# A change to a kernel

A Trainium2 kernel in raw Bass. Each change is traced through the code before it is run; then its result is given, and at the end why.

## The inputs

From the reference program:

~~~python
D_MODEL = 2048
BATCH = 1
SEQ = 256
DEPTH = 2
N_A = DEPTH // 2
N_B = DEPTH - N_A
A_QK_DIM = 128
A_V_DIM = 2 * A_QK_DIM
A_HEADS = D_MODEL // A_V_DIM
A_WIDTH = A_HEADS * A_V_DIM
B_HEAD_DIM = 128
B_HEADS = D_MODEL // B_HEAD_DIM
B_WIDTH = B_HEADS * B_HEAD_DIM
BLOCK = 128
NEG = -1e30
EPS = 1e-5
DN_ALPHA = (2.0 * DEPTH) ** 0.25
DN_BETA = (8.0 * DEPTH) ** -0.25
DEPTH_2 = 1
GRID_W = 64
CTX_LEN = 256
N_MIXERS = 2
S5_GROUP = 16
S5_GROUPS = D_MODEL // S5_GROUP
S5_STATE = 64
S5_DT_MIN = 0.001
S5_DT_MAX = 0.1
HG_HEADS = 16
HG_DK = D_MODEL // HG_HEADS
HG_DV = D_MODEL // HG_HEADS
HG_CHUNK = 32
MLP_HIDDEN = 4 * D_MODEL
NORM_EPS = 1e-6
_drawn_inputs = setup_inputs
def setup_inputs(seed=0):
    out = dict(first_inputs(seed))
    for name, value in second_inputs(seed + 1).items():
        if name != "x":
            out[name + "_2"] = value
    return out
def setup_inputs(seed=0):
    import zlib
    import numpy as np
    out = dict(_drawn_inputs(seed))
    spreads = {}
    factors = {'b_mod': 5.731,
     'a_lam_q1': 7.892,
     'a_lam_k1': 8.0,
     'a_lam_q2': 8.0,
     'a_lam_k2': 6.597,
     'a_subln_g': 25.873,
     'kv_b_mod': 8.0,
     'ctx_2': 83.456,
     'c_ctx_2': 158.848,
     'norm_mix_pre_2': 3.799,
     'norm_mix_post_2': 4.011,
     'norm_mlp_pre_2': 3.584,
     'norm_mlp_post_2': 4.133,
     's5_a_re_2': 200.0,
     's5_a_im_2': 3.732,
     's5_log_dt_2': 4.764,
     's5_b_re_2': 4.348,
     's5_b_im_2': 4.294,
     's5_c_re_2': 4.315,
     's5_c_im_2': 4.269}
    for name, (base, spread) in spreads.items():
        noise = np.random.default_rng([zlib.crc32(name.encode()), seed]).standard_normal(out[name].shape)
        drawn = base * np.exp(spread * noise) if base else spread * noise
        out[name] = __import__('jax').numpy.asarray(drawn.astype(out[name].dtype))
    for name, factor in factors.items():
        out[name] = (out[name] * factor).astype(out[name].dtype)
    return out
~~~

## The kernel

This version passes the check below. Parts that the changes do not touch are left out, as marked.

~~~python
import math
from contextlib import ExitStack
import concourse.bass as bass
from concourse import mybir
F32 = mybir.dt.float32
ALU = mybir.AluOpType
ACT = mybir.ActivationFunctionType
AX = mybir.AxisListType.X
MUL, ADD, SUB, MAX, MIN = ALU.mult, ALU.add, ALU.subtract, ALU.max, ALU.min
D = 2048
KT = 16
ALPHA = 4.0 ** 0.25
LAM_INIT = 0.8 - 0.6 * math.exp(-0.3 * 0)
QK_SCALE = 128.0 ** -0.5
GELU_C = math.sqrt(2.0 / math.pi)
NSLOT = 3
SLOTF = 4096
DOUBLINGS = 10
class Queue:
    def __init__(self, sem):
        self.sem, self.n, self.items, self.seen = sem, 0, [], {}
    def wait(self, *tokens):
        for tok in tokens:
            if tok is None:
                continue
            if not isinstance(tok[-1], int):
                self.wait(*tok)
                continue
            sem, val = tok
            if self.seen.get(id(sem), 0) < val:
                self.seen[id(sem)] = val
                self.items.append(lambda e, s=sem, v=val: e.wait_ge(s, v))
    def do(self, fn, *tokens, inc=True):
        self.wait(*tokens)
        if inc:
            self.n += 1
            self.items.append(lambda e, f=fn: f(e).then_inc(self.sem, 1))
        else:
            self.items.append(fn)
        return (self.sem, self.n)
    @property
    def t(self):
        return (self.sem, self.n)
    def run(self, e):
        for f in self.items:
            f(e)
def pipeline(n, stages):
    for t in range(n + len(stages) - 1):
        for s in range(len(stages) - 1, -1, -1):
            if 0 <= t - s < n:
                stages[s](t - s)
def build(nc, A, out):
    with ExitStack() as ctx:
        sem = lambda name: ctx.enter_context(nc.semaphore(name))
        P, V, S, G = (Queue(sem(n)) for n in ("s_pe", "s_dve", "s_act", "s_pool"))
        SP = Queue(sem("s_sp"))
        dma_count = {}
        def dma(q, dst, src, s, *tokens):
            q.wait(*tokens)
            dma_count[s] = dma_count.get(s, 0) + 16
            q.items.append(lambda e: e.dma_start(dst, src).then_inc(sems[s], 16))
            return (sems[s], dma_count[s])
        sems = {n: sem("d_" + n) for n in (
            ["rows", "x", "ctx", "lam", "sub", "b", "c", "ar", "ai", "dt", "hc", "ms", "cl0", "cl1", "kk", "out", "bc0", "bc1", "zf", "qkv", "sd"]
            + ["ringx"] + [f"st{i}" for i in range(4)] + ["at0", "at1", "at3", "p0", "p1", "p2", "p3", "x1"]
            + [f"ring{i}" for i in range(NSLOT)])}
        sb = lambda name, n: ctx.enter_context(nc.sbuf_tensor(name, [128, n], F32))
        ring = sb("ring", NSLOT * SLOTF)
        AR = sb("arena", 28672)
        LT = sb("LT", 2 * 128 * 17)
        L1, L2 = LT[:, 0:2304], LT[:, 2304:4352]
        MSB = sb("MSB", 2048)
        BBD = sb("BBD", 512)
        sm = sb("sm", 16 * 128)
        ident = sb("ident", 128)
        cols = sb("cols", 512)
        MODC = sb("MODC", 416)
        SF = sb("SF", 256 * 2)
        LR8 = sb("LR8", 256)
        LS8 = sb("LS8", 256)
        st = sb("st", 256)
        ACC = sb("ACC", 512)
        SUBG = sb("SUBG", 256)
        banks = [ctx.enter_context(nc.psum_tensor(f"bank{i}", [128, 512], F32)) for i in range(8)]
        m_state_d = nc.dram_tensor("m_state", [128, 128 * 256], F32).ap()
        cl_d = nc.dram_tensor("cl_out", [128, 128 * 256], F32).ap()
        proj_d = [nc.dram_tensor(f"proj{i}", [128, 4096], F32).ap() for i in range(4)]
        toep_d = nc.dram_tensor("toep", [8, 16, 128, 128], F32).ap()
        def reg(off, n):
            return AR[:, off:off + n]
        slots = [{"ap": ring[:, i * SLOTF:(i + 1) * SLOTF], "sem": f"ring{i}", "free": None} for i in range(NSLOT)]
        turn_of = {"n": 0}
        def next_slot():
            sl = slots[turn_of["n"] % len(slots)]
            turn_of["n"] += 1
            return sl
        def add_slot(ap, *tokens):
            k = turn_of["n"] % len(slots)
            slots[:] = slots[k:] + slots[:k]
            slots.insert(0, {"ap": ap, "sem": "ringx", "free": tokens})
            turn_of["n"] = 0
        def drop_slot():
            k = turn_of["n"] % len(slots)
            slots[:] = slots[k:] + slots[:k]
            turn_of["n"] = 0
            x_ = next(sl for sl in slots if sl["sem"] == "ringx")
            slots.remove(x_)
            return x_["free"]
        def load(src):
            sl = next_slot()
            n = 1
            for d_ in src.shape[1:]:
                n *= d_
            tv = sl["ap"][:, 0:n]
            if len(src.shape) == 3:
                tv = tv.rearrange("p (a b) -> p a b", a=src.shape[1])
            return sl, tv, dma(SP, tv, src, sl["sem"], sl["free"])
        def load_w(W, k0, n0, n=256):
            return load(W[k0:k0 + 2048, n0:n0 + n].rearrange("(k p) n -> p k n", p=128))
        def take(fn):
            return fn()
        def release(i, tok):
            i["free"] = tok
        bank_free = [None] * 8
        turn = {}
        def bank(group):
            k = turn.get(group, 0)
            turn[group] = k + 1
            i = group[k % len(group)]
            return i, banks[i], bank_free[i]
        GA = (0, 1, 2)
        GB = (3, 4)
        GC = (5, 6)
        def mm(o, l, r, start, stop, *w, inc=False):
            return P.do(lambda e: e.matmul(o, l, r, start=start, stop=stop, skip_group_check=True), *w, inc=inc)
        def tr(o, i, *w, inc=False, k=128):
            idn = ident[0:k, 0:k]
            return P.do(lambda e: e.transpose(o, i, idn), *w, inc=inc)
        def tt(q, o, a, b, op, *w):
            return q.do(lambda e: e.tensor_tensor(o, a, b, op), *w)
        def ts(q, o, a, s1, s2, o1, o2, *w):
            if s2 is None:
                return q.do(lambda e: e.tensor_scalar(o, a, s1, None, o1), *w)
            return q.do(lambda e: e.tensor_scalar(o, a, s1, s2, o1, o2), *w)
        def stt(o, a, s, b, o1, o2, *w):
            return V.do(lambda e: e.scalar_tensor_tensor(out=o, in0=a, scalar=s, in1=b, op0=o1, op1=o2), *w)
        def act(o, i, f, *w, **kw):
            return S.do(lambda e: e.activation(o, i, f, **kw), *w)
        def recip(o, a, *w):
            return V.do(lambda e: e.reciprocal(o, a), *w)
        def copy(q, o, a, *w):
            if q is S:
                return S.do(lambda e: e.copy(o, a), *w)
            return q.do(lambda e: e.tensor_copy(o, a), *w)
        def rsqrt(o, v, tmp, *w):
            a = act(tmp, v, ACT.Ln, *w)
            b = act(o, tmp, ACT.Exp, a, scale=-0.5)
            tt(V, tmp, o, o, MUL, b)
            tt(V, tmp, tmp, v, MUL, V.t)
            ts(V, tmp, tmp, -0.5, 1.5, MUL, ADD, V.t)
            return tt(V, o, o, tmp, MUL, V.t)
# ... lines 162 to 164 left out
        vecs = [("c", A["c"].rearrange("a (r n) -> (a r) n", n=128), 16),
# ... lines 166 to 171 left out
                ("npost", A["norm_mix_post_2"].rearrange("l (r n) -> (l r) n", n=128), 16),
                ("mpre", A["norm_mlp_pre_2"].rearrange("l (r n) -> (l r) n", n=128), 16),
                ("mpost", A["norm_mlp_post_2"].rearrange("l (r n) -> (l r) n", n=128), 16)]
        col = {}
        pos = 0
        rows_base = 0
        for name, src, n in vecs:
            col[name] = pos
            r = 0
            while r < n:
                tile, p0 = (pos + r) // 128, (pos + r) % 128
                m = min(n - r, 128 - p0)
                rows_tok = dma(SP, reg(rows_base + tile * 128, 128)[p0:p0 + m, :], src[r:r + m, :], "rows")
                r += m
            pos += n
# ... lines 187 to 195 left out
        for tile in range((ncol + 127) // 128):
            m = min(128, ncol - tile * 128)
            i, b, fr = bank(GA)
            t = tr(b[:, 0:m], reg(rows_base + tile * 128, 128)[0:m, :], rows_tok, id_tok, fr, inc=True, k=m)
            bank_free[i] = copy(V, cols[:, tile * 128:tile * 128 + m], b[:, 0:m], t)
        rows_read = P.t
        def C(name, a=0, n=16):
            return cols[:, col[name] + a:col[name] + a + n]
        cact = sm[:, 15 * 128:15 * 128 + 48]
        tmp = sm[:, 15 * 128 + 48:15 * 128 + 96]
        ts(V, tmp, C("c", 0, 48), -80.0, None, MAX, None, V.t)
        t = act(tmp, tmp, ACT.Exp, V.t, scale=-1.0)
        ts(V, tmp, tmp, 1.0, None, ADD, None, t)
        recip(tmp, tmp, V.t)
        cact_tok = tt(V, cact, tmp, C("c", 0, 48), MUL, V.t)
        cpair = cact[:, 16:48].rearrange("p (v k) -> p k v", v=2)
        MB0 = banks[7]
        m_off = {"m2": 0, "m2x": 96, "m0": 128, "kv": 176, "m1": 208}
        mod_tok = {}
        ones = sm[:, 14 * 128:14 * 128 + 1]
        ones_tok = V.do(lambda e: e.memset(ones, 1.0))
        acc_free = [None, None]
        wm, wm2 = A["w_mod"], A["w_mod_2"][0]
        groups = [("m0s", wm[0], "m0", 0, 32, "bm", 0), ("m2a", wm2, "m2", 0, 32, "bm2", 0),
                  ("m0g", wm[0], "m0", 32, 48, "bm", 0), ("m1s", wm[1], "m1", 0, 32, "bm", 48),
                  ("kv", A["kv_w_mod"], "kv", 0, 32, "bkv", 0), ("m1g", wm[1], "m1", 32, 48, "bm", 48), ("m2b", wm2, "m2", 32, 80, "bm2", 0),
                  ("m2c", wm2, "m2", 80, 96, "bm2", 0)]
        jobs = [(g, nt) for g in groups for nt in range(g[3], g[4], 2)]
        def mod(n=1, dve=False):
            for _ in range(n):
                mod_sums()
                if not jobs:
                    return
                (name, W, dst, nt0, nt1, bias, boff), nt = jobs.pop(0)
                base = m_off[dst]
                c0 = 0 if dst in ("m0", "m1") or dst == "kv" else 16
                i, w, tok = take(lambda: load_w(W, 0, 128 * nt))
                if name != "m2a" and dve:
                    h = mod.turn % 2
                    mod.turn += 1
                    a = mod.room[h]
                    ends = [None] * len(a)
                    for k in range(KT):
                        c_ = k % len(a)
                        if k < len(a):
                            ends[c_] = ts(V, a[c_], w[:, k, :], cact[:, c0 + k:c0 + k + 1], None, MUL, None, tok,
                                          acc_free[h], cact_tok)
                        else:
                            ends[c_] = stt(a[c_], w[:, k, :], cact[:, c0 + k:c0 + k + 1], a[c_], MUL, ADD, ends[c_])
                    release(i, V.t)
                    mod.pending.append((h, a, base + nt, V.t))
                else:
                    for j in range(2):
                        for k in range(KT):
                            if name == "m2a":
                                o, r = MB0[:, 256 + 2 * (nt + j):258 + 2 * (nt + j)], cpair[:, k, :]
                            else:
                                o, r = MB0[:, base + nt + j:base + nt + j + 1], cact[:, c0 + k:c0 + k + 1]
                            t = mm(o, w[:, k, j * 128:(j + 1) * 128], r, k == 0, k == KT - 1, tok, cact_tok,
                                   inc=(j == 1 and k == KT - 1))
                    release(i, t)
                if nt + 2 == nt1:
                    mod_sums()
                    if name == "m2a":
                        pr = MB0[:, 256:320].rearrange("p (n v) -> p v n", v=2)
                        tt(V, MODC[:, 0:32], pr[:, 0, :], C(bias, 0, 32), ADD, P.t)
                        tt(V, MODC[:, 96:128], pr[:, 1, :], C(bias, 0, 32), ADD)
                    else:
                        tt(V, MODC[:, base + nt0:base + nt1], MB0[:, base + nt0:base + nt1],
                           C(bias, boff + nt0, nt1 - nt0), ADD, P.t)
                    mod_tok[name] = V.t
                    P.wait(V.t)
        mod.turn = 0
        mod.pending = []
        mod.room = [[reg(4096 + 512 * h, 256), reg(4096 + 512 * h + 256, 256)] for h in range(2)]
        def mod_sums():
            for h, a, o, at in mod.pending:
                for j in range(2):
                    for n, x_ in enumerate(a):
                        acc_free[h] = mm(MB0[:, o + j:o + j + 1], x_[:, 128 * j:128 * j + 128], ones, n == 0,
                                         n == len(a) - 1, at, ones_tok, inc=(n == len(a) - 1))
            mod.pending = []
        def mod_until(name, **kw):
            while name not in mod_tok:
                mod(1, **kw)
        def M(name, a, n=16):
            return MODC[:, m_off[name] + a:m_off[name] + a + n]
        def bcast(dst, colap, *w):
            toks = []
            for q in range(4):
                i, b, fr = bank(GC)
                for j in range(4):
                    k = 4 * q + j
                    t = mm(b[:, 128 * j:128 * j + 128], colap[:, k:k + 1].to_broadcast([128, 128]), ident[:, :],
                           True, True, fr, *w, inc=(j == 3))
                bank_free[i] = copy(S, dst[:, 512 * q:512 * q + 512], b[:, :], t, *w)
            return bank_free[i]
        def x_transposed(src, dst, acol_, bcol_, *w):
            for k2 in range(8):
                i, b, fr = bank(GA)
                for j in range(2):
                    for t2 in range(2):
                        k = 2 * k2 + j
                        t = tr(b[:, 256 * j + 128 * t2:256 * j + 128 * t2 + 128], src[:, t2, 128 * k:128 * k + 128],
                               fr, *w, inc=(j == 1 and t2 == 1))
                for j in range(2):
                    k = 2 * k2 + j
                    if k2 % 2 == 0:
                        tok = ts(V, dst[:, k, :], b[:, 256 * j:256 * j + 256], acol_[:, k:k + 1], bcol_[:, k:k + 1],
                                 MUL, ADD, t, *w)
                    else:
                        tok2 = act(dst[:, k, :], b[:, 256 * j:256 * j + 256], ACT.Identity, t, *w,
                                   scale=acol_[:, k:k + 1], bias=bcol_[:, k:k + 1])
                bank_free[i] = V.t if k2 % 2 == 0 else S.t
            return tok, tok2
        R1, R2, R3, R4, R5 = 0, 4096, 8192, 12288, 16384
        def rms_stat(xv, junk, slot, eps, *w):
            for t2 in range(2):
                a = act(junk, xv[:, t2, :], ACT.Square, *w, S.t, accum_out=st[:, slot + 2 + t2:slot + 3 + t2])
            ts(V, st[:, slot + 2:slot + 4], st[:, slot + 2:slot + 4], 1.0 / D, eps, MUL, ADD, S.t)
            return rsqrt(st[:, slot:slot + 2], st[:, slot + 2:slot + 4], st[:, slot + 4:slot + 6], V.t)
        def make_u(xv, hv, rslot, abc, bbc, hc, hc2, U, step, *w):
            pe, pm, arrived = [None, None], [None, None], {}
            def rows(pc):
                cs = slice(256 * pc, 256 * pc + 256)
                hb = hc[:, 2048 * (pc % 2):2048 * (pc % 2) + 2048].rearrange("p (q n) -> p q n", q=8)
                for t2 in range(2):
                    stt(hv[:, t2, cs], xv[:, t2, cs], st[:, rslot + t2:rslot + t2 + 1], abc[:, cs], MUL, MUL, *w)
                for t2 in range(2):
                    tt(V, hv[:, t2, cs], hv[:, t2, cs], bbc[:, cs], ADD, V.t)
                for t2 in range(2):
                    arrived[pc] = dma(S, hb[16 * t2:16 * t2 + 16, :, :], hv[:, t2, cs], f"at{pc % 2}", V.t, pm[pc % 2])
# ... lines 328 to 348 left out
            return S.t
        def by_pair(dst, src, s_, q_, *w):
            n = dst.shape[1] // 2
            for d_ in range(2):
                for g2 in range(2):
                    tok = dma(q_, dst[64 * d_:64 * d_ + 64, n * g2:n * g2 + n], src[d_, 64 * g2:64 * g2 + 64], s_, *w)
            return tok
        hT = reg(24576, 4096).rearrange("p (k n) -> p k n", k=16)
# ... lines 357 to 360 left out
        for r_, nm in enumerate(("re", "im")):
# ... lines 362 to 366 left out
        mod.room = [[ACC[:, 0:256]], [ACC[:, 256:512]]]
# ... lines 368 to 378 left out
        gx = ACC
        def project(pnl):
            which, loc = pnl // 8, pnl % 8
            sbi = stage["n"] % len(stage["bufs"])
# ... lines 383 to 418 left out
        GXB = MSB[:, 1536:2048]
# ... lines 420 to 475 left out
        bank_free[i] = copy(V, sm[:, 0:512], b[:, :], t)
# ... lines 477 to 504 left out
        def to_state(raw_fn, dst, tok, *w):
            for r_ in range(2):
                for h4 in range(4):
                    i, b, fr = bank(GA)
                    for j in range(4):
                        for g2 in range(2):
                            t = mm(b[64 * g2:64 * g2 + 64, 128 * j:128 * j + 128], raw_fn(r_, g2, 4 * h4 + j),
                                   ident[:, :], True, True, tok, fr, inc=(j == 3 and g2 == 1))
                    bank_free[i] = copy(S, dst[:, r_, :, 4 * h4:4 * h4 + 4].rearrange("p d h -> p h d"),
                                        b[:, :].rearrange("p (h d) -> p h d", h=4), t, *w)
            return bank_free[i]
# ... lines 516 to 521 left out
        def bcw(x):
            return x.unsqueeze(2).to_broadcast([128, 128, 16])
# ... lines 524 to 530 left out
        def cmul(xr, xi, Lv, T, d0, outr, outi, t1, t2, neg, w_r, w_i):
            o4 = lambda y: y.rearrange("p (d t h) -> p d t h", d=8, t=T)
            for k in range(0, 8, 8):
                X = lambda x: x[:, d0:d0 + 8, :].unsqueeze(2).to_broadcast([128, 8, T, 16])
# ... lines 535 to 560 left out
        KK = reg(R1, 3840).rearrange("p (a j h) -> p a j h", a=16, j=15)
# ... lines 562 to 628 left out
        for t2 in range(2):
# ... lines 630 to 659 left out
        U = reg(R4, 4096).rearrange("p (g c) -> p g c", c=32)
# ... lines 661 to 669 left out
        rt = rms_stat(ctxv, hc[:, 0:2048], 0, 1e-6, ctx_tok, slot_read)
# ... lines 671 to 682 left out
        GXB = reg(R1 + 2048, 512)
        S.wait(stage["after"])
        pend["bl_free"] = (P.t, V.t, S.t, G.t)
        pend["ms"] = old_stage
        def bl_make(ch):
            return cmul(Bb[:, 0], Bb[:, 1], L2v, 8, 8 * ch, blr, bli, bt1, bt2, False,
                        (pend["bl_free"],), (pend["bl_free"],))[1]
# ... lines 690 to 703 left out
        def bl_v(ch):
            pend["v_pe"], pend["v_tok"] = v_matmuls(vmat, U, 8 * ch, Vc[:, :, :, 8 * ch:8 * ch + 8],
                                                    pend["ms_ready"], u_tok)
# ... lines 707 to 722 left out
        def chunk_step(cur, nxt, vk, *w, q=V):
            tt(q, t_1, cur, LR8[:, :], MUL, q.t, *w)
            tt(q, l_swap(t_2), l_swap(cur)[:, ::-1, :], l_swap(LS8[:, :]), MUL)
            tt(q, t_1, t_1, vk, ADD, q.t)
            return tt(q, nxt, t_1, t_2, ADD, q.t)
        scan = {"cur": stA, "nxt": stB, "k": 0}
        def scan_ctx(n):
            for k in range(scan["k"], min(scan["k"] + n, 32)):
                chunk_step(scan["cur"], scan["nxt"], Vc[:, k].rearrange("p r d -> p (r d)"), v_ctx)
                scan["cur"], scan["nxt"], scan["k"] = scan["nxt"], scan["cur"], k + 1
        V.do(lambda e: e.memset(stA, 0.0))
        xv = reg(0, 4096).rearrange("p (t n) -> p t n", t=2)
# ... lines 735 to 740 left out
        bcA, bcB = reg(12288, 2048), reg(14336, 2048)
        phase0 = (V.t, P.t, S.t, cl_all, ms_all)
        q_tok = dma(SP, reg(8192, 4096), proj_d[0], "p0", phase0, proj_tok[0])
# ... lines 744 to 746 left out
        g_tok = dma(SP, reg(0, 4096), proj_d[3], "p3", stage_read, proj_tok[3])
        V.wait(phase0)
        S.wait(phase0)
        def plus1(dst, a, *w):
            return ts(V, dst, a, 1.0, None, ADD, None, *w)
        def dense_T(hin, W, n0, npan, dst_fn, *w, side=None):
            for pnl in range(npan):
                i, wt, tok = take(lambda: load_w(W, 0, n0 + 256 * pnl))
                bi, b, fr = bank(GA)
                P.wait(fr, *w)
                for j in range(2):
                    for k in range(KT):
                        t = mm(b[:, 256 * j:256 * j + 256], wt[:, k, 128 * j:128 * j + 128], hin[:, k, :],
                               k == 0, k == KT - 1, tok, inc=(j == 1 and k == KT - 1))
                release(i, t)
                bank_free[bi] = dst_fn(pnl, b[:, :].rearrange("p (j n) -> p j n", j=2), t)
                if side:
                    side()
        def dense_N(hin, W, n0, npan, dst_fn, *w, kslots=1, side=None):
            for pnl in range(npan):
                bb = [bank(GB), bank(GC)] if kslots > 1 else [bank(GB), bank(GB)]
                for ks in range(kslots):
                    i, wt, tok = take(lambda: load_w(W, 2048 * ks, n0 + 256 * pnl))
                    for t2 in range(2):
                        bi, b, fr = bb[t2]
                        for k in range(KT):
                            t = mm(b[:, 0:256], hin[:, ks * KT + k, 128 * t2:128 * t2 + 128], wt[:, k, :],
                                   ks == 0 and k == 0, ks == kslots - 1 and k == KT - 1, tok, fr, *w,
                                   inc=(k == KT - 1))
                        if ks == kslots - 1:
                            bank_free[bi] = dst_fn(pnl, t2, b[:, 0:256], t)
                    release(i, t)
                if side:
                    side()
        def silu_panel(dst, ps, tk, ex, extra=None):
            t = act(ex, ps, ACT.Sigmoid, tk, V.t)
            if extra is not None:
                tt(V, ex, ex, extra, MUL, t)
                t = V.t
            return tt(V, dst, ps, ex, MUL, t)
        def put_q(pnl, b, t):
            return S.do(lambda e: e.mul(qT[:, 2 * pnl:2 * pnl + 2, :], b, QK_SCALE), t)
        def put_k(pnl, b, t):
            return copy(V, kT[:, 2 * pnl:2 * pnl + 2, :], b, t)
        def put_v(pnl, t2, b, t):
            return copy(S, vN[:, t2, 256 * pnl:256 * pnl + 256], b, t)
        exb = MSB[:, 0:256]
        h_dead = P.t
        NBUF = 3
# ... lines 796 to 800 left out
        def items_a(i):
            return i // 2, i % 2
        def a_scores(i):
            h, t2 = items_a(i)
            w_ = 128 * (t2 + 1)
            bi, b, fr = bank(GA)
            for c in range(2):
                t = mm(b[:, 256 * c:256 * c + w_], qT[:, 2 * h + c, 128 * t2:128 * t2 + 128],
                       kT[:, 2 * h + c, 0:w_], True, True, fr, q_tok, k_tok, inc=(c == 1))
            info[i] = {"b": bi, "s": t}
# ... lines 811 to 828 left out
        def a_mix(i):
            h, t2 = items_a(i)
            w_ = 128 * (t2 + 1)
            n = info[i]
            p = wk[:, i % NBUF, :].rearrange("p (c s) -> p c s", c=2)[:, :, 0:w_]
            sb_ = stat[:, 6 * (i % NBUF):6 * (i % NBUF) + 6]
            recip(sb_[:, 4:6], sb_[:, 2:4], n["e"])
            tt(V, sb_[:, 5:6], sb_[:, 5:6], nlam, MUL, V.t)
            ts(V, p[:, 0, :], p[:, 0, :], sb_[:, 4:5], None, MUL, None, V.t)
            n["a"] = stt(p[:, 0, :], p[:, 1, :], sb_[:, 5:6], p[:, 0, :], MUL, ADD, V.t)
        def a_turn(i):
            h, t2 = items_a(i)
            n = info[i]
            p = wk[:, i % NBUF, 0:256]
            bi, b, fr = bank(GB)
            for s in range(t2 + 1):
                t = tr(b[:, 128 * s:128 * s + 128], p[:, 128 * s:128 * s + 128], n["a"], fr, inc=(s == t2))
            n["tr"] = t
            w_ = 128 * (t2 + 1)
            bank_free[bi] = copy(V, aT_[:, i % NBUF * 2:i % NBUF * 2 + 2, :].rearrange("p a b -> p (a b)")[:, 0:w_],
                                 b[:, 0:w_], t, info.get(i - NBUF, {}).get("pv"))
            n["aT"] = bank_free[bi]
# ... lines 851 to 871 left out
        x_tok = dma(G, xv, A["x"][0].rearrange("(t p) n -> p t n", p=128), "x1", V.t)
        def to_T(src, dst, *w):
            for k2 in range(8):
                i, b, fr = bank(GA)
                for j in range(2):
                    for t2 in range(2):
                        k = 2 * k2 + j
                        t = tr(b[:, 256 * j + 128 * t2:256 * j + 128 * t2 + 128], src[:, t2, 128 * k:128 * k + 128],
                               fr, *w, inc=(j == 1 and t2 == 1))
                q_ = V if k2 % 2 else S
                bank_free[i] = copy(q_, dst[:, 2 * k2:2 * k2 + 2, :], b[:, :].rearrange("p (j n) -> p j n", j=2),
                                    t, *w)
            return V.t, S.t
        oT = qT
        toks = to_T(oN, oT, V.t, P.t)
        dmod = lambda: mod(1, dve=True)
        def residual(toks, W, gdone, side=None):
            def put(pnl, t2, b, t):
                cs = slice(256 * pnl, 256 * pnl + 256)
                tmp_ = MSB[:, 256 * t2:256 * t2 + 256]
                r = tt(V, tmp_, b, bcA[:, cs], MUL, t, gdone, V.t)
                stt(xv[:, t2, cs], xv[:, t2, cs], ALPHA, tmp_, MUL, ADD, V.t)
                return r
            dense_N(oT, W, 0, 8, put, *toks, side=side)
            return V.t
        def layer_norm(l, *w):
# ... lines 898 to 907 left out
            for t2 in range(2):
                for hf in range(2):
                    cs = slice(1024 * hf, 1024 * hf + 1024)
                    ts(V, xv[:, t2, cs], xv[:, t2, cs], mv[:, t2, 0:1], st[:, 6 + t2:7 + t2], SUB, MUL, V.t)
                    tt(V, xv[:, t2, cs], xv[:, t2, cs], bcA[:, cs], MUL, V.t, lg)
                    tt(V, xv[:, t2, cs], xv[:, t2, cs], bcB[:, cs], ADD, V.t, lb)
            return V.t
        mod_until("m0g", dve=True)
        gb = bcast(bcA, M("m0", 32), mod_tok["m0g"], P.t)
        residual((toks, x_tok), A["a_w_out"][0], gb, side=lambda: (dmod(), scan_ctx(4)))
        xt = layer_norm(0, V.t)
        gN = reg(20480, 4096).rearrange("p (t n) -> p t n", t=2)
        add_slot(reg(16384, 4096), V.t)
        h1 = hT
        mod_until("m1s", dve=True)
        sc2 = st[:, 110:126]
        plus1(sc2, M("m1", 16), xt, P.t, S.t)
        toks = x_transposed(xv, h1, sc2, M("m1", 0), V.t, P.t)
        dense_T(h1, A["b_w_in"][0], 0, 8, put_q, *toks, side=dmod)
        q_tok = S.t
        def put_g2(pnl, t2, b, t):
            return silu_panel(gN[:, t2, 256 * pnl:256 * pnl + 256], b, t, exb)
        dense_N(h1, A["b_w_in"][0], 2048, 8, put_g2, *toks, side=dmod)
        g_tok = V.t
        mod_until("kv", dve=True)
        plus1(sc2, M("kv", 16), V.t, P.t, S.t)
        toks = x_transposed(xv, h1, sc2, M("kv", 0), V.t, P.t)
        dense_T(h1, A["kv_w"], 0, 8, put_k, *toks, side=dmod)
        k_tok = V.t
        dense_N(h1, A["kv_w"], 2048, 8, put_v, *toks, side=dmod)
        v_tok = S.t
        zw = sm[:, 768:1024].rearrange("p (k n) -> p k n", k=16)
# ... lines 940 to 945 left out
        for t2 in range(2):
            for k in range(KT):
                t = mm(b[:, 16 * t2:16 * t2 + 16], h1[:, k, 128 * t2:128 * t2 + 128], zw[:, k, :], k == 0, k == KT - 1,
                       fr, zf_tok, *toks, inc=(t2 == 1 and k == KT - 1))
        bz = b[:, 0:32].rearrange("p (t h) -> p t h", t=2)
        zz = sm[:, 1120:1152].rearrange("p (t h) -> p t h", t=2)
        bank_free[bi] = tt(V, zz, bz, bf.unsqueeze(1).to_broadcast([128, 2, 16]), ADD, t, zf_tok)
        ts(V, tz, zz, -1.0, None, MUL, None, V.t)
        tt(V, tz, tz, zz, MIN, V.t)
        t = act(tz, tz, ACT.Exp, V.t)
        t = act(tz, tz, ACT.Ln, t, bias=1.0)
        ts(V, lf, zz, 0.0, None, MIN, None, V.t)
        tt(V, lf, lf, tz, SUB, V.t, t)
        nFT = sm[:, 1408:1664]
        bi, b, fr = bank(GA)
        for s in range(2):
            t = mm(b[0:16, 0:256], lf[:, s, :], tri[:, s, :], s == 0, s == 1, V.t, fr, mask_tok, inc=(s == 1))
        bank_free[bi] = ts(V, nFT[0:16, :], b[0:16, 0:256], -1.0, None, MUL, None, t)
        FN = sm[:, 1664:1696].rearrange("p (t h) -> p t h", t=2)
        bi, b, fr = bank(GA)
        for t2 in range(2):
            for s_ in range(t2 + 1):
                t = mm(b[:, 16 * t2:16 * t2 + 16], tri[:, s_, 128 * t2:128 * t2 + 128], lf[:, s_, :], s_ == 0, s_ == t2,
                       fr, inc=(s_ == t2))
        bank_free[bi] = copy(V, FN, b[:, 0:32].rearrange("p (t h) -> p t h", t=2), t)
        f_tok = V.t
        h_dead = P.t
        info.clear()
        wk2 = L2[:, 0:1024].rearrange("p (i x) -> p i x", i=4)
        stat2 = st[:, 128:144]
        def f_scores(i):
            h, t2 = i // 2, i % 2
            w_ = 128 * (t2 + 1)
            bi, b, fr = bank(GA)
            sel = ident[0:16, h:h + 1]
            mm(b[:, 0:w_], qT[:, h, 128 * t2:128 * t2 + 128], kT[:, h, 0:w_], True, False, fr, q_tok, k_tok, f_tok)
            t = mm(b[:, 0:w_], sel.to_broadcast([16, 128]), nFT[0:16, 0:w_], False, True, inc=True)
            info[i] = {"b": bi, "s": t}
        def f_soft(i):
            h, t2 = i // 2, i % 2
            w_ = 128 * (t2 + 1)
            n = info[i]
            p = wk2[:, i % 4, 0:w_]
            s_ = stat2[:, 4 * (i % 4):4 * (i % 4) + 4]
            bank_free[n["b"]] = stt(p, banks[n["b"]][:, 0:w_], FN[:, t2, h:h + 1], negm[:, t2, 0:w_], ADD, ADD,
                                    n["s"], mask_tok, info.get(i - 4, {}).get("tr"), V.t)
            V.do(lambda e: e.tensor_reduce(s_[:, 0:1], p, AX, MAX, negate=True), V.t, info.get(i - 4, {}).get("o"))
            act(p, p, ACT.Exp, V.t, bias=s_[:, 0:1], accum_out=s_[:, 1:2])
            n["e"] = S.t
        def f_turn(i):
            h, t2 = i // 2, i % 2
            w_ = 128 * (t2 + 1)
            n = info[i]
            p = wk2[:, i % 4, 0:w_]
            bi, b, fr = bank(GB)
            for s in range(t2 + 1):
                t = tr(b[:, 128 * s:128 * s + 128], p[:, 128 * s:128 * s + 128], n["e"], fr, inc=(s == t2))
            n["tr"] = t
            bank_free[bi] = copy(S, aT_[:, i % 3 * 2:i % 3 * 2 + 2, :].rearrange("p a b -> p (a b)")[:, 0:w_],
                                 b[:, 0:w_], t, info.get(i - 3, {}).get("pv"))
            n["aT"] = bank_free[bi]
        def f_out(i):
# ... lines 1008 to 1011 left out
            for s in range(t2 + 1):
                t = mm(b[:, 0:128], av[:, 128 * s:128 * s + 128], vN[:, s, 128 * h:128 * h + 128],
                       s == 0, s == t2, n["aT"], fr, v_tok, inc=(s == t2))
            n["pv"] = t
            s_ = stat2[:, 4 * (i % 4):4 * (i % 4) + 4]
            recip(s_[:, 2:3], s_[:, 1:2], n["e"])
            cs = slice(128 * h, 128 * h + 128)
            bank_free[bi] = stt(oN[:, t2, cs], b[:, 0:128], s_[:, 2:3], gN[:, t2, cs], MUL, MUL, V.t, t, h_dead, g_tok)
            n["o"] = V.t
        pipeline(32, [f_scores, f_soft, f_turn, f_out])
        toks = to_T(oN, oT, V.t, P.t)
        gb = bcast(bcA, M("m1", 32), mod_tok["m1g"], V.t, P.t)
        abc, bbc = reg(24576, 2048), reg(26624, 2048)
        a1 = bcast(abc, acol2, P.t)
        a2 = bcast(bbc, M("m2", 0))
        residual(toks, A["b_w_out"][0], gb, side=dmod)
        slot_read = drop_slot()
        xt = layer_norm(1, V.t)
        everything = (V.t, P.t, S.t, G.t)
        def load_cl(n):
            i = next_slot()
            t_ = i["ap"]
            dma(SP, t_[:, 0:2048], cl_d[:, n * 2048:(n + 1) * 2048], i["sem"], i["free"])
            tok = dma(SP, t_[:, 2048:4096], cl_d[:, 16384 + n * 2048:16384 + (n + 1) * 2048], i["sem"])
            return i, t_.rearrange("p (b d r x) -> p b d r x", b=2, d=8, r=2), tok
        def load_toep(n):
            i = next_slot()
            t_ = i["ap"][:, 0:2048].rearrange("p (g x) -> p g x", x=128)
            for qq in range(8):
                src = toep_d[qq].rearrange("a (b h) x -> h (a b) x", h=16)[:, 16 * n:16 * n + 16, :]
                tok = dma(SP, t_[16 * qq:16 * qq + 16, :, :], src, i["sem"], i["free"])
            return i, t_, tok
        SP.wait(ms_all, cl_all, kk_all)
        hcL, hc2L = reg(4096, 4096), reg(8192, 4096)
        hL = reg(16384, 4096).rearrange("p (t n) -> p t n", t=2)
        UL = LT[:, 0:4096].rearrange("p (g c) -> p g c", c=32)
        VL = reg(20480, 8192).rearrange("p (f k r d) -> p f k r d", f=2, k=32, r=2)
        rt = rms_stat(xv, reg(12288, 2048), 0, 1e-6, *everything)
        u_tok = make_u(xv, hL, 0, abc, bbc, hcL, hc2L, UL, lambda i: None, a1, a2, rt, *everything, slot_read)
        u_read = (V.t, P.t, u_tok)
        S.wait(u_read)
        v_half = {}
        def v_part(f):
            for d_ in range(2):
                for sl in range(2):
                    d0 = 64 * d_ + 32 * f + 16 * sl
                    i, wt, tok = take(lambda: load(m_state_d[:, d0 * 256:d0 * 256 + 4096]))
                    mv = wt.rearrange("p (d r m) -> p d r m", d=16, r=2)
                    for hf in range(2):
                        c0 = 32 * d_ + 16 * sl + 8 * hf
                        t, v_half[f] = v_matmuls(mv[:, 8 * hf:8 * hf + 8], UL, d0 + 8 * hf,
                                                 VL[:, f, :, :, c0:c0 + 8], tok, u_tok)
                        if hf:
                            release(i, t)
                        yield
        Sb = reg(4096, 16384).rearrange("p (r v d g c) -> p r v d g c", r=2, v=2, d=64, g=2)
# ... lines 1068 to 1070 left out
        s_tok, scan_done = {}, {}
        def scan_part(f, side, at):
            half = lambda y: y.rearrange("p (r v d) -> p r v d", r=2, v=2)[:, :, :, 32 * f:32 * f + 32]
            cur, nxt = stA, stB
            saved = None
            hs = slice(32 * f, 32 * f + 32)
            for k in range(32):
                for g2 in range(2):
                    pp = slice(64 * g2, 64 * g2 + 64)
                    c3 = half(cur)[pp]
                    copy(S, Sb[pp, :, 0, hs, g2, k], c3[:, :, 0], V.t, u_read)
# ... lines 1082 to 1090 left out
                if k % at == at - 1:
                    next(side, None)
            s_tok[f], scan_done[f] = S.t, V.t
            for _ in side:
                pass
        Y = reg(20480, 8192).rearrange("p (k q g h) -> p k q g h", k=8, q=8, g=8)
        def y_part(f):
            for q in range(4 * f, 4 * f + 4):
                i1, cl, tok1 = take(lambda: load_cl(q))
                i2, wt, tok2 = take(lambda: load_toep(q))
                for g4 in range(2):
                    bi, b, fr = bank(GA)
                    for j in range(4):
# ... lines 1104 to 1106 left out
                        for d_ in range(2):
                            for r_ in range(2):
                                mm(o, SbD[:, r_, 64 * d_ + gp, :, :].rearrange("p g c -> p (g c)"),
                                   cl[:, d_, gg, r_, :], d_ == 0 and r_ == 0, False, tok1, fr, s_tok[f], z0)
                        for g2 in range(2):
                            t = mm(b[32 * g2:32 * g2 + 32, 128 * j:128 * j + 128], UL[:, gp + 64 * g2, :],
                                   wt[:, 2 * gg + g2, :], False, True, tok2, inc=(j == 3 and g2 == 1))
                    bank_free[bi] = copy(V if f and g4 else S,
                                         Y[0:64, q, :, 4 * g4:4 * g4 + 4, :].rearrange("p q g h -> p g q h"),
                                         b[0:64, :].rearrange("p (g q h) -> p g q h", g=4, q=8), t, scan_done[f])
                    if g4:
                        release(i1, t)
                        release(i2, t)
                    yield
        for _ in v_part(0):
# ... lines 1122 to 1124 left out
        for _ in y_part(1):
            pass
        y_tok = (V.t, S.t, P.t)
        zT = reg(4096, 4096).rearrange("p (k n) -> p k n", k=16)
        for k8 in range(8):
            bi, b, fr = bank(GA)
            for q in range(8):
                t = tr(b[:, 64 * q:64 * q + 64], Y[0:64, k8, q, :, :].rearrange("p g h -> p (g h)"), fr, y_tok, inc=(q == 7), k=64)
            bv = b[:, :].rearrange("p (q g c) -> p q g c", q=8, g=2)
            ends = []
            for g2 in range(2):
                ends.append(copy(S if k8 % 2 else V, zT[:, 8 * g2 + k8, :].rearrange("p (c q) -> p q c", q=8), bv[:, :, g2, :],
                                 t, y_tok))
            bank_free[bi] = tuple(ends)
        z_tok = (V.t, S.t, P.t)
        for q in range(4):
            z = reg(4096 + 1024 * q, 1024)
            e_ = reg(8192 + 1024 * q, 1024)
            tt(V, e_, z, z, MUL, z_tok)
            ts(V, e_, e_, 0.044715, 1.0, MUL, ADD, V.t)
            tt(V, e_, e_, z, MUL, V.t)
            t = act(e_, e_, ACT.Sigmoid, V.t, scale=2.0 * GELU_C)
            tt(V, z, z, e_, MUL, t)
        gelu_tok = V.t
        aN = reg(12288, 4096).rearrange("p (t n) -> p t n", t=2)
        def put_a(pnl, t2, b, t):
            return copy(S, aN[:, t2, 256 * pnl:256 * pnl + 256], b, t, z_tok)
        dense_N(zT, A["s5_w_glu_2"][0], 0, 8, put_a, gelu_tok, side=dmod)
        a_tok = S.t
        def put_mix(pnl, t2, b, t):
            t = act(exb, b, ACT.Sigmoid, t, V.t)
            o = aN[:, t2, 256 * pnl:256 * pnl + 256]
            tt(V, o, o, exb, MUL, t, a_tok)
            return t
        dense_N(zT, A["s5_w_glu_2"][0], 2048, 8, put_mix, gelu_tok, side=dmod)
        mod_until("m2b", dve=True)
        pcol = st[:, 64:80]
        tt(V, pcol, M("m2", 32), C("npost"), MUL, V.t)
        bcA = reg(24576, 2048)
        gb = bcast(bcA, pcol, V.t, z_tok)
        rt = rms_stat(aN, reg(16384, 2048), 0, 1e-6, V.t)
        tmpN = reg(4096, 4096).rearrange("p (t n) -> p t n", t=2)
        glu_read = P.t
        for t2 in range(2):
            for hf in range(2):
                cs = slice(1024 * hf, 1024 * hf + 1024)
                stt(tmpN[:, t2, cs], aN[:, t2, cs], st[:, t2:t2 + 1], bcA[:, cs], MUL, MUL, rt, gb, glu_read)
                tt(V, xv[:, t2, cs], xv[:, t2, cs], tmpN[:, t2, cs], ADD, V.t)
        rt = rms_stat(xv, reg(16384, 2048), 0, 1e-6, V.t)
        for t2 in range(2):
            ts(V, tmpN[:, t2, :], xv[:, t2, :], st[:, t2:t2 + 1], None, MUL, None, rt)
        stt(pcol, M("m2", 64), 1.0, C("mpre"), ADD, MUL, P.t, V.t)
        h2T = reg(20480, 4096).rearrange("p (k n) -> p k n", k=16)
        toks = x_transposed(tmpN, h2T, pcol, M("m2", 48), V.t)
        hid = reg(4096, 16384).rearrange("p (k n) -> p k n", k=64)
        dead = (P.t, V.t, S.t)
        def put_h(pnl, b, t):
            o = hid[:, 2 * pnl:2 * pnl + 2, :]
            r = act(o, b, ACT.Relu, t, dead)
            tt(G, o, o, o, MUL, r)
            return r
        dense_T(h2T, A["w_mlp_in_2"][0], 0, 32, put_h, *toks, side=dmod)
        mod_until("m2c", dve=True)
        pcol2 = st[:, 80:96]
        tt(V, pcol2, M("m2", 80), C("mpost"), MUL)
        gb = bcast(bcA, pcol2, V.t, rt)
        yN = reg(20480, 4096).rearrange("p (t n) -> p t n", t=2)
        h2_read = P.t
        def put_y(pnl, t2, b, t):
            return copy(V if t2 else S, yN[:, t2, 256 * pnl:256 * pnl + 256], b, t, h2_read)
        dense_N(hid, A["w_mlp_out_2"][0], 0, 8, put_y, G.t, kslots=4)
        rt = rms_stat(yN, reg(26624, 2048), 0, 1e-6, V.t, S.t)
        out_v = out[0].rearrange("(t p) n -> p t n", p=128)
        for t2 in range(2):
            stt(yN[:, t2, :], yN[:, t2, :], st[:, t2:t2 + 1], bcA, MUL, MUL, rt, gb)
            o_t = tt(V, xv[:, t2, :], xv[:, t2, :], yN[:, t2, :], ADD, V.t)
            o_tok = dma(SP, out_v[:, t2, :], xv[:, t2, :], "out", o_t)
        SP.wait(o_tok, V.t, S.t, P.t, G.t)
        assert not jobs and not mod.pending
        block = ctx.enter_context(nc.Block())
        @block.sync
        def _(e):
            SP.run(e)
        @block.gpsimd
        def _(e):
            G.run(e)
        @block.scalar
        def _(e):
            S.run(e)
        @block.vector
        def _(e):
            V.run(e)
        @block.tensor
        def _(e):
            P.run(e)
_INS = ["x", "c", "w_mod", "b_mod", "ln_g", "ln_b", "a_w_in", "a_w_out", "a_lam_q1", "a_lam_k1", "a_lam_q2",
        "a_lam_k2", "a_subln_g", "kv_w_mod", "kv_b_mod", "kv_w", "kv_b_f", "b_w_in", "b_w_out", "c_2", "ctx_2",
        "c_ctx_2", "w_mod_2", "b_mod_2", "norm_mix_pre_2", "norm_mix_post_2", "norm_mlp_pre_2", "norm_mlp_post_2",
        "w_mlp_in_2", "w_mlp_out_2", "s5_a_re_2", "s5_a_im_2", "s5_log_dt_2", "s5_b_re_2", "s5_b_im_2",
        "s5_c_re_2", "s5_c_im_2", "s5_d_2", "s5_w_glu_2"]
def kernel(**inputs):
    import numpy as _np
    import concourse.bacc as _bacc
    from concourse.bass_utils import run_bass_kernel_spmd as _run
    nc = _bacc.Bacc("TRN2", target_bir_lowering=False, num_devices=1)
    arrays, args = {}, {}
    for name in _INS:
        a = _np.ascontiguousarray(inputs[name])
        arrays[f"in_{name}"] = a
        args[name] = nc.dram_tensor(f"in_{name}", a.shape, mybir.dt.from_np(a.dtype), kind="ExternalInput").ap()
    out = nc.dram_tensor("out_0", (1, 256, 2048), F32, kind="ExternalOutput").ap()
    build(nc, args, out)
    r = _run(nc, [arrays], core_ids=[0])
    return r.results[0]["out_0"]
~~~

## The check

Each version is built for the chip and then run in the instruction-level simulator with its race detector on. The run must end, and the outputs must be finite and agree with the reference within bounds. A version can fail by a data race, a semaphore race, a deadlock, NaN or inf, wrong values, a read of memory that it has not written, or a refusal by the build. The simulator fills memory that was never written with NaN and refuses most reads of bytes that still belong to an earlier tile.

## Change 1, to the kernel above

~~~diff
--- before.py
+++ after.py
@@ -3,6 +3,7 @@
 import concourse.bass as bass
 from concourse import mybir
 F32 = mybir.dt.float32
+F32R = mybir.dt.float32r
 ALU = mybir.AluOpType
 ACT = mybir.ActivationFunctionType
 AX = mybir.AxisListType.X
@@ -66,11 +67,6 @@
             + [f"ring{i}" for i in range(NSLOT)])}
         sb = lambda name, n: ctx.enter_context(nc.sbuf_tensor(name, [128, n], F32))
         ring = sb("ring", NSLOT * SLOTF)
-        AR = sb("arena", 28672)
-        LT = sb("LT", 2 * 128 * 17)
-        L1, L2 = LT[:, 0:2304], LT[:, 2304:4352]
-        MSB = sb("MSB", 2048)
-        BBD = sb("BBD", 512)
         sm = sb("sm", 16 * 128)
         ident = sb("ident", 128)
         cols = sb("cols", 512)
@@ -80,7 +76,14 @@
         LS8 = sb("LS8", 256)
         st = sb("st", 256)
         ACC = sb("ACC", 512)
-        SUBG = sb("SUBG", 256)
+        first = ctx.enter_context(ExitStack())
+        sb1 = lambda name, n: first.enter_context(nc.sbuf_tensor(name, [128, n], F32))
+        AR = sb1("arena", 28672)
+        LT = sb1("LT", 2 * 128 * 17)
+        L1, L2 = LT[:, 0:2304], LT[:, 2304:4352]
+        MSB = sb1("MSB", 2048)
+        BBD = sb1("BBD", 512)
+        SUBG = sb1("SUBG", 256)
         banks = [ctx.enter_context(nc.psum_tensor(f"bank{i}", [128, 512], F32)) for i in range(8)]
         m_state_d = nc.dram_tensor("m_state", [128, 128 * 256], F32).ap()
         cl_d = nc.dram_tensor("cl_out", [128, 128 * 256], F32).ap()
@@ -1174,26 +1177,116 @@
         for t2 in range(2):
             ts(V, tmpN[:, t2, :], xv[:, t2, :], st[:, t2:t2 + 1], None, MUL, None, rt)
         stt(pcol, M("m2", 64), 1.0, C("mpre"), ADD, MUL, P.t, V.t)
-        h2T = reg(20480, 4096).rearrange("p (k n) -> p k n", k=16)
-        toks = x_transposed(tmpN, h2T, pcol, M("m2", 48), V.t)
-        hid = reg(4096, 16384).rearrange("p (k n) -> p k n", k=64)
-        dead = (P.t, V.t, S.t)
-        def put_h(pnl, b, t):
-            o = hid[:, 2 * pnl:2 * pnl + 2, :]
-            r = act(o, b, ACT.Relu, t, dead)
-            tt(G, o, o, o, MUL, r)
-            return r
-        dense_T(h2T, A["w_mlp_in_2"][0], 0, 32, put_h, *toks, side=dmod)
+        dead = (P.t, V.t, S.t, G.t)
+        raw = reg(20480, 4096).rearrange("p (k n) -> p k n", k=16)
+        first.close()
+        sbr = lambda name, n: ctx.enter_context(nc.sbuf_tensor(name, [128, n], F32R))
+        x_mlp = sb("x_mlp", 4096)
+        HH, HL, DH, DL = (sbr(n_, 4096) for n_ in ("in_hi", "in_lo", "hid_hi", "hid_lo"))
+        Y = sb("y_mlp", 4096)
+        bcB = sb("bcB", 2048)
+        SQ = sb("sq", 1024)
+        WHI, WLO = sbr("w_hi", 4096), sbr("w_lo", 4096)
+        xv = x_mlp[:, :].rearrange("p (t n) -> p t n", t=2)
+        by_k = lambda a: a[:, :].rearrange("p (k n) -> p k n", k=16)
+        HHk, HLk, DHk, DLk, WHk, WLk = (by_k(a) for a in (HH, HL, DH, DL, WHI, WLO))
+        yN = Y[:, :].rearrange("p (t n) -> p t n", t=2)
+        def split(hi, lo, src, *w):
+            h = copy(S, hi, src, *w)
+            return h, tt(V, lo, src, hi, SUB, h, *w)
+        steps = []
+        for g in range(4):
+            for p in range(8):
+                steps.append(("in", g, p))
+            for p in range(8):
+                steps.append(("out", g, p))
+        q_free = [dead] * 4
+        q_tok = [None] * 4
+        pair_free = [(bank_free[2 * i], bank_free[2 * i + 1]) for i in range(3)]
+        hid_tok = [None] * 8
+        h_tok = [None] * 4
+        y_tok = [None] * 8
+        sq_free = [None, None]
+        now = {}
+        def split_w(n, q):
+            if n >= len(steps):
+                return
+            kind, g, p = steps[n]
+            if q == 0:
+                if kind == "in":
+                    now["w"] = take(lambda: load_w(A["w_mlp_in_2"][0], 0, 2048 * g + 256 * p))
+                else:
+                    now["w"] = take(lambda: load_w(A["w_mlp_out_2"][0], 2048 * g, 256 * p))
+            i, wt, tok = now["w"]
+            ks = slice(4 * q, 4 * q + 4)
+            q_tok[q] = split(WHk[:, ks, :], WLk[:, ks, :], wt[:, ks, :], tok, q_free[q])
+            if q == 3:
+                release(i, (V.t, S.t))
+        def multiply(n, q):
+            kind, g, p = steps[n]
+            pr = n % 3
+            a_hi, a_lo = (HHk, HLk) if kind == "in" else (DHk, DLk)
+            w_ = (h_tok[q],) if kind == "in" else (hid_tok[2 * q], hid_tok[2 * q + 1])
+            P.wait(pair_free[pr], q_tok[q], *w_)
+            for j in range(2):
+                o = banks[2 * pr + j][:, 0:256]
+                for k in range(4 * q, 4 * q + 4):
+                    for m, (wx, ax) in enumerate(((WHk, a_hi), (WHk, a_lo), (WLk, a_hi))):
+                        blk = slice(128 * j, 128 * j + 128)
+                        l_, r_ = (wx[:, k, blk], ax[:, k, :]) if kind == "in" else (ax[:, k, blk], wx[:, k, :])
+                        t = mm(o, l_, r_, k == 0 and m == 0, k == KT - 1 and m == 2,
+                               inc=(j == 1 and k == 4 * q + 3 and m == 2))
+            q_free[q] = t
+            return t
+        def finish(n, t):
+            kind, g, p = steps[n]
+            pr = n % 3
+            for j in range(2):
+                b = banks[2 * pr + j][:, 0:256]
+                if kind == "in":
+                    act(SQ[:, 512 * (p % 2) + 256 * j:512 * (p % 2) + 256 * j + 256], b, ACT.Relu, t, dead,
+                        sq_free[p % 2])
+                else:
+                    o = yN[:, j, 256 * p:256 * p + 256]
+                    if g == 0:
+                        y_tok[p] = copy(V, o, b, t, h_tok)
+                    else:
+                        y_tok[p] = tt(V, o, b, o, ADD, t, y_tok[p])
+            if kind == "in":
+                pair_free[pr] = S.t
+                sq = SQ[:, 512 * (p % 2):512 * (p % 2) + 512]
+                t = tt(V, sq, sq, sq, MUL, S.t)
+                sq3 = sq.rearrange("p (k n) -> p k n", k=2)
+                hid_tok[p] = split(DHk[:, 2 * p:2 * p + 2, :], DLk[:, 2 * p:2 * p + 2, :], sq3, t)
+                sq_free[p % 2] = V.t
+            else:
+                pair_free[pr] = V.t
+        for q in range(4):
+            split_w(0, q)
+        stt(pcol, M("m2", 64), 1.0, C("mpre"), ADD, MUL, dead)
+        toks = x_transposed(tmpN, raw, pcol, M("m2", 48), V.t)
+        pair_free[0] = (pair_free[0], bank_free[0], bank_free[1])
+        pair_free[1] = (pair_free[1], bank_free[2], bank_free[3])
+        for q in range(4):
+            ks = slice(4 * q, 4 * q + 4)
+            h_tok[q] = split(HHk[:, ks, :], HLk[:, ks, :], raw[:, ks, :], toks, P.t)
+        last = None
+        for n in range(len(steps)):
+            for q in range(4):
+                t = multiply(n, q)
+                if q == 0 and n:
+                    finish(n - 1, last)
+                split_w(n + 1, q)
+            last = t
+            if n % 4 == 1:
+                mod(1, dve=True)
+        finish(len(steps) - 1, last)
         mod_until("m2c", dve=True)
         pcol2 = st[:, 80:96]
         tt(V, pcol2, M("m2", 80), C("mpost"), MUL)
+        bcA = bcB[:, :]
         gb = bcast(bcA, pcol2, V.t, rt)
-        yN = reg(20480, 4096).rearrange("p (t n) -> p t n", t=2)
-        h2_read = P.t
-        def put_y(pnl, t2, b, t):
-            return copy(V if t2 else S, yN[:, t2, 256 * pnl:256 * pnl + 256], b, t, h2_read)
-        dense_N(hid, A["w_mlp_out_2"][0], 0, 8, put_y, G.t, kslots=4)
-        rt = rms_stat(yN, reg(26624, 2048), 0, 1e-6, V.t, S.t)
+        rt = rms_stat(yN, ring[:, 0:2048], 0, 1e-6, V.t, S.t)
         out_v = out[0].rearrange("(t p) n -> p t n", p=128)
         for t2 in range(2):
             stt(yN[:, t2, :], yN[:, t2, :], st[:, t2:t2 + 1], bcA, MUL, MUL, rt, gb)
~~~

### Trace

1. The diff, hunk by hunk.
- Hunk 1 adds `F32R = mybir.dt.float32r`.
- Hunk 2 removes `AR`, `LT`, `MSB`, `BBD` from the front of the SBUF allocations.
- Hunk 3 allocates those four and `SUBG` last, under an inner stack `first`.
- Hunk 4 replaces the MLP. It calls `first.close()` and allocates `x_mlp`, `HH`, `HL`, `DH`, `DL`, `Y`, `bcB`, `SQ`, `WHI`, `WLO`. It rebinds `xv`, `yN`, `bcA`, and runs 64 steps of hi/lo matmuls on banks 0 to 5. The `put_h` waits on `dead` and the `put_y` wait on `h2_read` go; the last `rms_stat` junk moves to `ring[:, 0:2048]`.

2. Space per partition, in 4-byte elements. The set under `first` is 28672 + 4352 + 2048 + 512 + 256 = 35840. The new set is 4096 + 16384 + 4096 + 2048 + 1024 + 8192 = 35840. The sums are equal, and the first set is closed before the second opens, so the peak is unchanged. The equality indicates an intended overlay.

3. The overlay, taking the freed range as refilled in allocation order (the allocator's code is not printed). Offsets from the old `AR` base:
- `x_mlp` 0–4095, the old `xv = reg(0, 4096)`.
- `HH` 4096–8191, the bytes of `tmpN`.
- `HL` 8192–12287; `DH` 12288–16383 (old `aN`); `DL` 16384–20479 (old junk).
- `Y` 20480–24575, the bytes of `raw`.
- `bcB` 24576–26623 (old `bcA`); `SQ` 26624–27647.
- `WHI` 27648–31743; `WLO` 31744–35839, over the arena's tail, `LT`, `MSB`, `BBD`, `SUBG`.

4. Are the float32r operands legal? Their producers are `copy(S, hi, src)` and `tt(V, lo, src, hi, SUB)`, both writing under a float32r tensor. The DMA in `load_w` still writes the float32 `ring`, so no cast is asked of the SP queue. In `multiply` both operands come from `WHk/WLk/HHk/HLk/DHk/DLk`, all float32r, shaped [128,128] and [128,256], with an fp32 output of 256 columns inside one bank. The `tt` mixes a float32 and a float32r input. Whether the build accepts that, the Trainium skill does not say; this stays open as a smaller risk.

5. `split_w(0, q)`, q = 0..3. It writes `WHk[:, 4q:4q+4]` after `tok` and `q_free[q] = dead`. `dead` holds all four engine counts after the pre-norm, which covers the old readers of `LT` and `exb` in `MSB`. `mod.room` is in `ACC`, outside the closed set. The `release(i, (V.t, S.t))` at q = 3 covers both readers of the slot. Closed by `dead`.

6. `x_transposed(tmpN, raw, ...)` runs after `first.close()` through access patterns on `arena`. `tmpN` was written under that name by `ts(V, tmpN[:, t2, :], xv...)`, and `HH` has not been written yet. `raw` is written and read under `arena`. The split into `HH` waits `toks, P.t`, so the transposes have finished reading `tmpN`. `toks` is the last VectorE write (k2 = 6) and the last ScalarE write (k2 = 7). The repeated `stt(pcol, ...)` waits `dead`, which includes the first one. The bytes are sound; whether the builder accepts a pattern on a closed tensor is not printed.

7. PSUM. Steps use pair `n % 3`: n = 0 banks 0,1; n = 1 banks 2,3; n = 2 banks 4,5; n = 63 banks 0,1. Each j has its own bank, `start` at k = 0, m = 0, so 48 matmuls form one group per bank. `finish(n-1)` runs after `multiply(n, 0)`, on another pair. `pair_free[pr]` is set in `finish(n)`, traced during step n+1, before `multiply(n+3, 0)` waits on it. After `x_transposed`, pairs 0 and 1 take the refreshed `bank_free[0..2]`. The closing `bcast` uses banks 5 and 6 with stale `bank_free`, but waits `V.t`, which follows `finish(63)`; bank 5's last reader is VectorE in `finish(62)`. No conflict.

8. The hidden buffer. `finish` of ("in", 1, 0), n = 16, overwrites `DHk[:, 0:2]`, read by steps 8..15. Its Relu waits `t = last`, the final matmul of step 16. The Trainium skill, "TensorE: Matmul & The Clock Gate", states that matmuls complete in program order, so that token covers step 15. Then `tt(sq)` waits `S.t` and the split waits that `tt`. On the read side, step 8 at q = 0 needs `hid_tok[0..1]`, set long before; q = 3 needs `hid_tok[7]`, set by `finish(7)` after `multiply(8, 0)`. `sq_free[p % 2]` holds the `lo` write, which waited on the `hi` copy. The chain holds.

9. `Y` over `raw`. The first write is `copy(V, o, b, t, h_tok)` at n = 8, and `h_tok` holds all eight reads of `raw`. For g = 0 the eight panels cover all of `yN` under `y_mlp`; g ≥ 1 waits `y_tok[p]`, the j = 1 operation of the previous group, issued after j = 0 on the in-order queue many instructions earlier. Coverage is full.

10. Ring. Three slots; `load_w` waits on the slot's release, traced earlier. `mod(1, dve=True)` runs at n = 1, 5, ..., between complete `split_w` groups. No wait points forward in trace order, so no cycle. The junk write to `ring[:, 0:2048]` waits `V.t, S.t`; all slot readers are VectorE or ScalarE instructions traced before. `bcB` is written whole by four `bcast` copies of 512.

11. Who writes `x_mlp`? The diff has `xv = x_mlp[:, :].rearrange(...)`. `split`, `multiply` and `finish` never name `xv`. No DMA or copy targets `x_mlp`. The residual stream was last written by `tt(V, xv[:, t2, cs], xv[:, t2, cs], tmpN[:, t2, cs], ADD, V.t)`, when `xv` was `reg(0, 4096)` of `arena`. The final add, `o_t = tt(V, xv[:, t2, :], xv[:, t2, :], yN[:, t2, :], ADD, V.t)`, at t2 = 0 reads columns 0–2047 of `x_mlp` with no write of `x_mlp` before it. With the layout of step 3 those bytes hold the right values but still belong to `arena`, and the check states that the simulator refuses such a read. With any other layout the bytes are another tensor's or unwritten. Every other new tensor (steps 5 to 10) is written under its own name first; `x_mlp` alone is not.

12. Weighing. A build refusal over float32r or the closed `arena` would come earlier, but no printed line or skill statement establishes it. No race or deadlock was found in steps 5 to 10. On every schedule the read in step 11 has no write of `x_mlp` before it. Partly left out and not relied on: `layer_norm`, `make_u`, `scan_part`, `y_part` and the other earlier functions. The forecast is that the run is refused for reading `x_mlp`, never written under that name.

Verdict before the run: it reads memory that it has not written, or goes out of bounds (chance of passing: 12 in 100).

### Result

The version read memory that it had not written, or went out of bounds.

~~~text
RuntimeError: Attempt to read data for sbuf tensor x_mlp (id: 21) accessed memory that's potentially conflicting with
  - arena (line 80, 
~~~

## Trying a fix

Step 11 found this fault: the refused sbuf tensor `x_mlp` (id: 21) is the rebound `xv`, and `arena` (line 80; message cut there) owns the residual. The final add must read the old `xv` and write `x_mlp` before the output DMA.

~~~diff
--- before.py
+++ after.py
@@ -1188,5 +1188,5 @@
         SQ = sb("sq", 1024)
         WHI, WLO = sbr("w_hi", 4096), sbr("w_lo", 4096)
-        xv = x_mlp[:, :].rearrange("p (t n) -> p t n", t=2)
+        x_out = x_mlp[:, :].rearrange("p (t n) -> p t n", t=2)
         by_k = lambda a: a[:, :].rearrange("p (k n) -> p k n", k=16)
         HHk, HLk, DHk, DLk, WHk, WLk = (by_k(a) for a in (HH, HL, DH, DL, WHI, WLO))
@@ -1291,6 +1291,6 @@
         for t2 in range(2):
             stt(yN[:, t2, :], yN[:, t2, :], st[:, t2:t2 + 1], bcA, MUL, MUL, rt, gb)
-            o_t = tt(V, xv[:, t2, :], xv[:, t2, :], yN[:, t2, :], ADD, V.t)
-            o_tok = dma(SP, out_v[:, t2, :], xv[:, t2, :], "out", o_t)
+            o_t = tt(V, x_out[:, t2, :], xv[:, t2, :], yN[:, t2, :], ADD, V.t)
+            o_tok = dma(SP, out_v[:, t2, :], x_out[:, t2, :], "out", o_t)
         SP.wait(o_tok, V.t, S.t, P.t, G.t)
         assert not jobs and not mod.pending
~~~

The add now reads the residual under `arena`, which wrote it, and writes each half of `x_mlp` before the DMA reads that half. Space stays at 35840 elements. The patch relies on the layout of step 3: no other new tensor may cover `arena` 0 to 4095. The add then works in place, element on element. A value error in the float32r splits could still show once the run reaches the output, but passing is likelier. Chance of passing: 80 in 100.

The patched version passed the check.

The run confirms that the final add's read through `arena` passes and that the output agrees within bounds; the patched version was not run on a chip. With the layout of step 3 every address stays the same, so the patch likely only quiets the check, by reading the residual under `arena`; the add of change 1 wrote `x_mlp` too, but read it first. It gives up no part of the change. The "must" of the try is too strong: a copy of the old `xv` into `x_mlp` after `first.close()`, with `xv` itself not rebound and the add reading `x_out`, could serve as well, though it was not run.

## Why change 1 failed

The rule comes from the check's statement: most reads, under another tensor's name, of bytes that still belong to an earlier tensor are refused. Before the change the add was protected by `xv` staying a view of `arena`, the name under which the residual was written.

Likely only the checker objects, since the same addresses would hold the right residual. That rests on the allocator, which is not printed; not run on a chip.

The trace in hindsight. Step 11 decided it, by the right cause. Step 10's "all slot readers are VectorE or ScalarE instructions" holds for the loads of the new MLP but is false over the whole kernel: TensorE also reads ring slots earlier, through `wt` in `dense_T` and `dense_N`. Those reads are covered by `release(i, t)`, which the slot's next load waits on. Step 9 is right about `y_tok[p]` only for j = 0: `finish` reassigns it inside the j loop, so the j = 1 add waits on the j = 0 add of its own group, which comes later on the same queue and still covers the previous group. The sums and offsets of steps 2 and 3 recount correctly.

The runs settle the doubts of steps 4 and 6: the build accepted the mixed float32 and float32r `tt` and the patterns on the closed `arena`. Step 3 rested on a guessed allocation order, with which the message and the pass of the patched version agree. Step 5 took `mod.room` as staying in `ACC` across left-out lines. The patched version showed no second fault.

To carry over. When a change closes an SBUF allocation and overlays new tensors on the freed bytes, find for each new name the write under that name that precedes its first read. Live data that must survive is read through its old view until it has been written under the new name.
